# A change to a kernel

A Trainium2 kernel in Tile for eight cores. Each change is traced through the code before it is run; then its result is given, and at the end why.

## The inputs

From the reference program:

~~~python
D_MODEL = 1024
BATCH = 1
SEQ = 512
DEPTH = 1
N_META = 16
RET_HEADS = 4
RET_QK_HEAD = 128
RET_V_HEAD = 256
RET_CHUNK = 128
ROPE_BASE = 10000.0
HY_WIDTH = D_MODEL
HY_SHORT_CONV = 3
HY_EMB_DIM = 33
HY_FILTER_ORDER = 64
HY_FAST_DECAY_PCT = 0.3
HY_SLOW_DECAY_PCT = 1.5
HY_DECAY_TARGET = 1e-2
N_EXPERTS = 16
EC_CAPACITY = 2
D_FF_EXPERT = 2 * D_MODEL
RMS_EPS = 1e-6
RET_QK_W = RET_HEADS * RET_QK_HEAD
RET_V_W = RET_HEADS * RET_V_HEAD
IN_SPLITS = (RET_QK_W, RET_QK_W, RET_V_W, RET_V_W, 3 * HY_WIDTH, D_MODEL, D_MODEL)
IN_PROJ_W = sum(IN_SPLITS)
kernel_name = 'hybrid_retention_hyena_ecmoe_encoder'
~~~

The reference program's inputs, by name, type and shape, before any split over the cores:

~~~text
x: bfloat16 [1, 512, 1024]
meta_tokens: bfloat16 [16, 1024]
norm1_g: bfloat16 [1, 1024]
w_in: bfloat16 [1, 1024, 8192]
ret_decay_fwd: bfloat16 [1, 4]
ret_decay_bwd: bfloat16 [1, 4]
ret_head_norm_g: bfloat16 [1, 1024]
w_ret_out: bfloat16 [1, 1024, 1024]
hy_conv_w: bfloat16 [1, 3, 3072]
hy_conv_b: bfloat16 [1, 3072]
hy_filt_w1: bfloat16 [1, 33, 64]
hy_filt_b1: bfloat16 [1, 64]
hy_filt_w2: bfloat16 [1, 64, 64]
hy_filt_b2: bfloat16 [1, 64]
hy_filt_w3: bfloat16 [1, 64, 64]
hy_filt_b3: bfloat16 [1, 64]
hy_filt_freq: bfloat16 [1, 64]
hy_filt_w4: bfloat16 [1, 64, 2048]
hy_skip: bfloat16 [1, 1024]
w_hy_out: bfloat16 [1, 1024, 1024]
w_o: bfloat16 [1, 1024, 1024]
norm2_g: bfloat16 [1, 1024]
w_router: bfloat16 [1, 1024, 16]
w_exp_gate: bfloat16 [1, 16, 1024, 2048]
w_exp_up: bfloat16 [1, 16, 1024, 2048]
w_exp_down: bfloat16 [1, 16, 2048, 1024]
final_norm_g: bfloat16 [1024]
~~~

## The kernel

This version passes the check below.

~~~python
import contextlib
import math
import ml_dtypes
import numpy as np
import concourse.bass as bass
import concourse.tile as tile
from concourse import mybir
T = 528
D = 1024
NE = 16
CAP = 66
FF = 2048
NCORE = 8
EPS = 1e-6
BF = mybir.dt.bfloat16
F16 = mybir.dt.float16
F32 = mybir.dt.float32
ALU = mybir.AluOpType
ACTF = mybir.ActivationFunctionType
AX = mybir.AxisListType
C8 = ("core_a", "core_b", "hbm")
K_D = 0
K_CA = 5
K_SA = 10
K_CAN = 15
K_TOK = 20
K_INV = 25
K_MB = 30
K_MBV = 31
K_ID = 32
K_SEL = K_ID + 128
K_FE = K_SEL + 66
K_SGN = K_FE + 66
NCF = K_SGN + 1
NW1 = 5
NW2 = 9
MAGIC = 12582912.0
TWO_PI = 2.0 * math.pi
class Placed:
    def __init__(self, pool, order=(), base=0):
        self.pool, self.at, self.end = pool, {}, base
        for name, size in order:
            self.place(name, size)
    def place(self, key, size):
        self.at[key] = self.end
        self.end += (size + 31) // 32 * 32
    def tile(self, shape, dt, name, tag=None, bufs=1):
        key = tag or name
        size = int(np.prod(shape[1:])) * (4 if dt == F32 else 2)
        if key not in self.at:
            self.place(key, ((size + 31) // 32 * 32) * bufs)
        kw = dict(tag=tag) if tag else {}
        return self.pool.tile(list(shape), dt, name=name, bufs=bufs, offset=self.at[key], **kw)
def input_shard_spec():
    return {
        "w_ret_out": (None, None, C8),
        "w_hy_out": (None, None, C8),
        "w_o": (None, None, C8),
        "hy_skip": (None, C8),
        "w_router": (None, C8, None),
        "final_norm_g": (C8,),
        "w_exp_gate": (None, C8, None, None),
        "w_exp_up": (None, C8, None, None),
        "w_exp_down": (None, C8, None, None),
    }
def _tables():
    p = np.arange(128)
    t = np.arange(T, dtype=np.float64)
    tn = t / (T - 1)
    fr = np.linspace(1e-4, 15, 16)
    a2 = (2 * np.pi * t / T)[:, None] * fr[None, :]
    feat = np.concatenate([tn[:, None], np.cos(a2), -np.sin(a2)], -1).T
    cf = np.zeros((NCORE, 128, NCF), np.float32)
    for r in range(NCORE):
        for j in range(5):
            n = 128 * j + p
            th = np.pi * (2 * n + 1) / 1056
            sc = -2.0 / 1056 * (n < T)
            cf[r, :, K_CA + j] = np.cos(th / 2) * sc
            cf[r, :, K_SA + j] = np.sin(th / 2) * sc
            cf[r, :, K_CAN + j] = -np.cos(th / 2) * sc
            tok = 16 + n if j < 4 else p
            cf[r, :, K_TOK + j] = tok
            cf[r, :, K_D + j] = (r % 2) * 264.0
            if j == 4:
                cf[r, :, K_INV + j] = np.where(p < 16, 0.0, 10000.0)
        cf[r, :, K_MB] = math.log(128.0 ** -0.5)
        cf[r, :, K_MBV] = np.where(p < 16, math.log(128.0 ** -0.5), -30000.0)
        cf[r, :, K_ID:K_ID + 128] = np.eye(128)
        for i in range(50):
            cf[r, i, K_SEL + 16 + i] = 1.0
        for i in range(16):
            cf[r, (66 if r == 0 else 50) + i, K_SEL + i] = 1.0
        cf[r, :, K_SGN] = 1.0 - 2.0 * (p % 2)
        cf[r, 0:33, K_FE:K_FE + 66] = feat[:, 66 * r:66 * r + 66]
    inv = 10000.0 ** (-np.arange(64) / 64.0)
    ang = inv[:, None] * t[None, :]
    cos, sin = np.cos(ang), np.sin(ang)
    mx, mn = math.log(1e-2) / 0.3, math.log(1e-2) / 1.5
    deltas = np.abs(np.linspace(mn, mx, D))
    winp = np.zeros((640, D))
    winp[:T] = np.exp(-tn[:, None] * deltas[None, :])
    ch = np.zeros((NCORE, 128, 1056 + 640), np.float16)
    for r in range(NCORE):
        ch[r, :64, 0:T] = cos
        ch[r, 64:, 0:T] = cos
        ch[r, :64, T:2 * T] = sin
        ch[r, 64:, T:2 * T] = -sin
        ch[r, :, 1056:] = winp[:, r * 128:(r + 1) * 128].reshape(5, 128, 128).transpose(1, 0, 2).reshape(128, 640)
    k = np.arange(T)
    ph = np.pi * ((np.outer(2 * k + 1, 2 * k + 1)) % 4224) / 2112
    dft = (-np.cos(ph)).astype(np.float16)
    dft0 = np.ascontiguousarray(dft[:512].reshape(4, 128, T).transpose(1, 0, 2))
    dft1 = np.ascontiguousarray(dft[512:])
    return cf, ch, dft0, dft1
def kernel(tc: tile.TileContext, ins: dict, outs: list) -> None:
    nc = tc.nc
    G = [list(range(8))]
    pid = nc.partition_id()
    half = pid % 2
    head = pid // 2
    cf_np, ch_np, dft0_np, dft1_np = _tables()
    cf_d = nc.inline_tensor(cf_np, name="cfd")
    ch_d = nc.inline_tensor(ch_np, name="chd")
    dft0_d = nc.inline_tensor(dft0_np, name="dftd0")
    dft1_d = nc.inline_tensor(dft1_np, name="dftd1")
    V, S, P, TE = nc.vector, nc.scalar, nc.gpsimd, nc.tensor
    sync_dep = mybir.DependencyInfo(mybir.DependencyClass.Sync, mybir.DependencyReason.DATA)
    ET = mybir.EngineType
    with contextlib.ExitStack() as es:
        sb = es.enter_context(tc.sbuf_pool(name="sb", bufs=1))
        wp = es.enter_context(tc.sbuf_pool(name="wp", bufs=NW1))
        ps = es.enter_context(tc.psum_pool(name="ps", bufs=1))
        def big(name="big", bufs=3):
            return ps.tile([128, 2, 512], F32, tag="big", bufs=bufs, name=name)
        def flat(t):
            return t[:].rearrange("p a b -> p (a b)")
        def small(shape=(128, 512), dt=F32, name="small"):
            return ps.tile(list(shape), dt, tag="small", bufs=2, name=name)
        def warm(n, k=512, wmat=None):
            pw_ = small(name="warm")
            if wmat is None:
                wmat = wo[:].rearrange("p c f -> p (c f)")
            for _ in range(n):
                TE.matmul(pw_[:, 0:k], wmat[:, 0:128], wmat[:, 0:k], start=True, stop=True)
        def rsqrt(out, in_):
            S.activation(out, in_, ACTF.Ln)
            S.activation(out, out, ACTF.Exp, scale=-0.5)
        LNEXP, SILU = "natural_log_exp_and_others", "silu_and_others"
        evXF = sb.tile([128, 8, 8, 66], F16, name="evXF")
        hT = evXF[:].rearrange("p c r f -> p c (r f)")
        evFv = evXF[:].rearrange("p c r f -> p (c r f)")[:, 0:4160].rearrange("p (q r f) -> p q r f", q=4, r=8).bitcast(BF)
        evF = [evFv[:, j] for j in range(4)]
        evHD = sb.tile([64, 640], F16, name="evHD")
        evHDv = evHD[:, 0:T].rearrange("p (r f) -> p r f", r=8)
        evA = sb.tile([128, 8, 528], F16, name="evA")
        evBH = sb.tile([128, 8, 640], F16, name="evBH")
        evB = evBH[:, :, 0:528]
        evH = evBH[:].bitcast(BF)
        evH4 = sb.tile([128, 8, 128], BF, name="evH4")
        P.memset(evH4[:], 0.0)
        evM = sb.tile([128, 8, 528], F16, name="evM")
        evP = sb.tile([128, 8, 85], F32, name="evP")
        evG = sb.tile([CAP, 8, 4], F32, name="evG")
        evY0 = sb.tile([CAP, 8, 128], BF, name="evY0")
        evY1 = sb.tile([CAP, 8, 128], BF, name="evY1")
        area = es.enter_context(tc.sbuf_pool(name="area", bufs=1))
        cc = es.enter_context(tc.collective(
            replica_groups=G, sems=17,
            shared_outs=[evXF[:], evHDv, evA[:], evB[:, :, 0:272], evB[:, :, 272:T], evM[:, :, 0:272], evM[:, :, 272:T], evP[:], evH[:, :, 0:512], evH4[0:16], evG[:], evY0[:], evY1[:], *evF]))
        sems = cc.sems
        es.enter_context(tc.manual_schedule(engines={ET.PE, ET.Activation, ET.DVE, ET.Pool, ET.SP}))
        ea = Placed(area, (
            ("hx", 2048), ("xn", 2048), ("hxT", 1056), ("wu1", 2048), ("wkk", 2048), ("wq", 2048), ("wg", 4096),
            ("hTq", 4224), ("wu2", 2048), ("wv", 4096), ("ch", 3392), ("wu0", 2048), ("mk", 5280), ("xn2", 5280),
            ("v", 2560), ("PT", 2640), ("kT", 1056), ("qT", 528), ("sg", 2112), ("osq", 1056), ("rso", 1056), ("csq", 1056)))
        def allgather(ev, mine, i, pat="R p c f -> S p (R c) f"):
            cc.remote_dma_broadcast_einops(ev, mine, remote_sem=sems[i], repeat=pat)
            cc.wait_inc(sems[i], 16, acquire=[ev])
        S.preload_act_table_set(LNEXP)
        dft = ea.tile([128, 2, 5, 640], F16, name="dft")
        S.dma_start(out=dft[:, 0, 0:2, 0:T], in_=dft0_d[:, 0:2, :])
        hx = ea.tile([82, D], BF, name="hx")
        xin = ins["x"][0]
        nc.sync.dma_start(out=hx[0:50, :], in_=xin[bass.ds(pid * 66, 50), :])
        nc.sync.dma_start(out=hx[50:66, :], in_=xin[bass.ds(((pid + 6) % 7) * 66 + 50, 16), :])
        nc.sync.dma_start(out=hx[66:82, :], in_=ins["meta_tokens"][:, :])
        cf = sb.tile([128, NCF], F32, name="cf")
        nc.sync.dma_start(out=cf[:], in_=cf_d[bass.ds(pid, 1), :, :].rearrange("a p f -> (a p) f"))
        prm0 = ea.tile([32, 128], BF, name="prm0")
        V.memset(prm0[:], 0.0)
        prm = ea.tile([32, 128], BF, name="prm")
        V.memset(prm[:], 0.0)
        S.dma_start(out=prm0[0:8, :], in_=ins["norm1_g"][0].rearrange("(c p) -> c p", p=128))
        mlp = ea.tile([64, 192], BF, name="mlp")
        mlpb = ea.tile([64, 4], BF, name="mlpb")
        mk = ea.tile([128, 5, 264], F32, name="mk")
        mk2 = ea.tile([128, 5, 264], F32, name="mk2", tag="xn2")
        P.iota(mk[:, 0:4, :], pattern=[[-128, 4], [1, 264]], base=-16, channel_multiplier=-1, allow_small_or_imprecise_dtypes=True)
        P.iota(mk[:, 4, :], pattern=[[1, 264]], base=0, channel_multiplier=-1, allow_small_or_imprecise_dtypes=True)
        dec = ea.tile([128, 2], BF, name="dec")
        P.dma_start(out=dec[:, 0:1], in_=ins["ret_decay_fwd"][0:1, bass.ds(head, 1)].to_broadcast([128, 1]))
        P.dma_start(out=dec[:, 1:2], in_=ins["ret_decay_bwd"][0:1, bass.ds(head, 1)].to_broadcast([128, 1]))
        P.dma_start(out=mlp[0:33, 0:64], in_=ins["hy_filt_w1"][0])
        for i, n in ((0, "hy_filt_b1"), (3, "hy_filt_freq")):
            P.dma_start(out=mlpb[:, i:i + 1], in_=ins[n][0].rearrange("(p o) -> p o", o=1))
        win_t = ins["w_in"][0].rearrange("(c p) f -> p c f", p=128)
        hist = []
        def wdma(out, in_, depth=5):
            d = nc.sync.dma_start(out=out, in_=in_)
            if len(hist) >= depth:
                tc.add_manual_dep(d.ins, hist[-depth].ins.name, sync_dep, reason="pace")
            hist.append(d)
        def wload(name, off, n):
            t = ea.tile([128, 8, n], BF, name=name)
            wdma(t[:], win_t[:, :, off])
            return t
        wu = [None] * 3
        wu[1] = wload("wu1", bass.ds(pid * 128 + 4096, 128), 128)
        nc.sync.dma_start(out=mlp[:, 64:128], in_=ins["hy_filt_w2"][0])
        nc.sync.dma_start(out=mlp[:, 128:192], in_=ins["hy_filt_w3"][0])
        for i, n in ((1, "hy_filt_b2"), (2, "hy_filt_b3")):
            nc.sync.dma_start(out=mlpb[:, i:i + 1], in_=ins[n][0].rearrange("(p o) -> p o", o=1))
        wdma(dft[:, 0, 2:4, 0:T], dft0_d[:, 2:4, :])
        V.memset(evHD[:, T:640], 0.0)
        ones_b = sb.tile([128, 128], BF, name="ones_b")
        V.memset(ones_b[:], 1.0 / 256)
        id16 = ea.tile([128, 128], F16, name="id16")
        V.tensor_copy(id16[:], cf[:, K_ID:K_ID + 128])
        idb = ea.tile([32, 32], BF, name="idb")
        V.tensor_copy(idb[:], cf[0:32, K_ID:K_ID + 32])
        sel = ea.tile([82, 66], F16, name="sel")
        V.tensor_copy(sel[:], cf[0:82, K_SEL:K_SEL + 66])
        st = ea.tile([82, 4], F32, name="st")
        xn = ea.tile([82, D], F16, name="xn")
        S.activation(xn[:], hx[:], ACTF.Square, accum_out=st[:, 0:1])
        V.tensor_scalar(st[:, 1:2], st[:, 0:1], 1.0 / D, EPS, ALU.mult, ALU.add)
        rsqrt(st[:, 2:3], st[:, 1:2])
        pp = small([128, 1024], BF, name="pp")
        TE.transpose(pp[:, 0:32], prm0[:], idb[:])
        pf = sb.tile([128, 40], F32, name="pf")
        V.tensor_copy(pf[:, 0:8], pp[:, 0:8])
        V.tensor_scalar(xn[:], hx[:], st[:, 2:3], None, ALU.mult)
        hxT = ea.tile([128, 8, 66], F16, name="hxT")
        for hh in range(2):
            px = small(name="pxT")
            for c in range(4):
                TE.matmul(px[:, 66 * c:66 * c + 66], xn[:, 128 * (4 * hh + c):128 * (4 * hh + c) + 128], sel[:], start=True, stop=True)
            hx_op = V.tensor_tensor(hxT[:, 4 * hh:4 * hh + 4, :], px[:, 0:264].rearrange("p (c f) -> p c f", c=4),
                            pf[:, 4 * hh:4 * hh + 4].unsqueeze(2).to_broadcast([128, 4, 66]), ALU.mult)
        allgather(evXF[:], hxT[:], 0, "R p c f -> S p c R f")
        wg = wload("wg", bass.ds(head * 256 + 2048, 256), 256)
        tc.add_manual_dep(hist[-1].ins, hx_op.ins.name, sync_dep, reason="exchange first")
        nc.sync.dma_start(out=prm[8:17, :],
                          in_=ins["hy_conv_w"][0].rearrange("k (s f) -> (k s) f", s=3)[:, bass.ds(pid * 128, 128)])
        nc.sync.dma_start(out=prm[17:20, :], in_=ins["hy_conv_b"][0].rearrange("(s f) -> s f", s=3)[:, bass.ds(pid * 128, 128)])
        nc.sync.dma_start(out=prm[20:21, :], in_=ins["hy_skip"][:, :])
        nc.sync.dma_start(out=prm[21:22, :], in_=ins["norm2_g"][0:1, bass.ds(pid * 128, 128)])
        nc.sync.dma_start(out=prm[22:30, :], in_=ins["norm2_g"][0].rearrange("(c p) -> c p", p=128))
        retg = ea.tile([128, 2], BF, name="retg")
        P.dma_start(out=retg[:], in_=ins["ret_head_norm_g"][0, bass.ds(head * 256, 256)].rearrange("(p o) -> p o", o=2))
        w4 = ea.tile([64, 2, 128], BF, name="w4")
        wdma(w4[:], ins["hy_filt_w4"][0].rearrange("k (i f) -> k i f", i=2)[:, :, bass.ds(pid * 128, 128)])
        wkk = wload("wkk", bass.ds(head * 128 + 512, 128), 128)
        ch = ea.tile([128, 1696], F16, name="ch")
        wdma(ch[:], ch_d[bass.ds(pid, 1), :, :].rearrange("a p f -> (a p) f"))
        wq = wload("wq", bass.ds(head * 128, 128), 128)
        wu[2] = wload("wu2", bass.ds(pid * 128 + 5120, 128), 128)
        wv = wload("wv", bass.ds(head * 256 + 1024, 256), 256)
        wu[0] = wload("wu0", bass.ds(pid * 128 + 3072, 128), 128)
        cosk, sink, win = ch[:, 0:T], ch[:, T:2 * T], ch[:, 1056:1696]
        P.memset(dft[:, :, 0:4, T:640], 0.0)
        V.memset(dft[:, :, 4, :], 0.0)
        wdma(dft[0:16, 0, 4, 0:T], dft1_d[:, :])
        wro = sb.tile([128, 4, 2, 128], BF, name="wro")
        wdma(wro[:], ins["w_ret_out"][0].rearrange("(h p s) f -> p h s f", h=4, s=2))
        wga = wload("wga", bass.ds(pid * 128 + 6144, 128), 128)
        wgb = wload("wgb", bass.ds(pid * 128 + 7168, 128), 128)
        who = sb.tile([128, 8, 128], BF, name="who")
        wdma(who[:], ins["w_hy_out"][0].rearrange("(c p) f -> p c f", p=128))
        xo = sb.tile([128, 5, 128], BF, name="xo")
        V.memset(xo[:, 4, :], 0.0)
        wdma(xo[:, 0:4, :], xin.rearrange("(j p) f -> p j f", p=128)[:, :, bass.ds(pid * 128, 128)])
        P.dma_start(out=xo[0:16, 4, :], in_=ins["meta_tokens"][:, bass.ds(pid * 128, 128)])
        wo = sb.tile([128, 8, 128], BF, name="wo")
        wdma(wo[:], ins["w_o"][0].rearrange("(c p) f -> p c f", p=128))
        wrb = sb.tile([128, NE], BF, name="wrb")
        P.dma_start(out=wrb[:], in_=ins["w_router"][0])
        gfb = sb.tile([128, 128], BF, name="gfb")
        P.dma_start(out=gfb[:], in_=ins["final_norm_g"].rearrange("(o f) -> o f", o=1).to_broadcast([128, 128]))
        wgu = {}
        wdn = {}
        pieces = []
        for e in range(2):
            for f4 in range(4):
                pieces += [(e, f4, 0), (e, f4, 1)]
            for f4 in range(4):
                pieces.append((e, f4, 2))
        def wpiece(i, pool):
            e, f4, m = pieces[i]
            sh = [128, 8, 512] if m < 2 else [128, 4, 1024]
            t = area.tile(sh, BF, name="wa%d" % i, offset=8192 * pool) if isinstance(pool, int) else \
                pool.tile(sh, BF, tag="w", name="w")
            if m < 2:
                src = ins[("w_exp_gate", "w_exp_up")[m]][0, e].rearrange("(c p) f -> p c f", p=128)
                for hh in range(4):
                    wdma(t[:, 2 * hh:2 * hh + 2, :], src[:, 2 * hh:2 * hh + 2, 512 * f4:512 * f4 + 512], 4 if i < 12 else 6)
                wgu[e, f4, m] = t
            else:
                src = ins["w_exp_down"][0, e].rearrange("(c p) f -> p c f", p=128)
                for hh in range(4):
                    wdma(t[:, hh, :], src[:, 4 * f4 + hh, :], 4 if i < 12 else 6)
                wdn[e, f4] = t
        for i in range(NW1):
            wpiece(i, wp)
        V.tensor_scalar(mk[:], mk[:], cf[:, K_D:K_D + 1], None, ALU.add)
        lgt = ea.tile([128, 8], F32, name="lgt")
        V.tensor_copy(lgt[:, 0:2], dec[:])
        V.tensor_scalar(lgt[:, 2:4], lgt[:, 0:2], -1.0, None, ALU.mult)
        V.tensor_tensor(lgt[:, 2:4], lgt[:, 2:4], lgt[:, 0:2], ALU.min)
        S.activation(lgt[:, 4:6], lgt[:, 2:4], ACTF.Exp)
        S.activation(lgt[:, 4:6], lgt[:, 4:6], ACTF.Ln, bias=1.0)
        mlpf = ea.tile([64, 196], F32, name="mlpf")
        V.tensor_copy(mlpf[0:33, 0:64], mlp[0:33, 0:64])
        V.tensor_copy(mlpf[:, 192:196], mlpb[:])
        V.tensor_copy(mlpf[:, 64:192], mlp[:, 64:192])
        V.tensor_scalar(lgt[:, 2:4], lgt[:, 0:2], 0.0, None, ALU.min)
        V.tensor_tensor(lgt[:, 2:4], lgt[:, 2:4], lgt[:, 4:6], ALU.subtract)
        V.tensor_scalar(lgt[:, 3:4], lgt[:, 3:4], -1.0, None, ALU.mult)
        def win_cols(j):
            return slice(16 + 128 * j, 144 + 128 * j) if j < 4 else slice(0, 128)
        def proj(w, wsel=slice(0, 128)):
            f = flat(big("pj"))
            for a, b in ((0, 512), (512, T)):
                for c in range(8):
                    TE.matmul(f[:, a:b], w[:, c, wsel], hT[:, c, a:b], start=(c == 0), stop=(c == 7))
            return f
        S.preload_act_table_set(SILU)
        hd = cf[0:33, K_FE:K_FE + 66]
        hd3 = ea.tile([64, 1, 66], F16, name="hd3")
        def layer(l, hd):
            kdim = 64 if l else 33
            pm = small(name="pm")
            TE.matmul(pm[0:64, 0:66], mlpf[0:kdim, 64 * l:64 * l + 64], hd, start=True, stop=True)
            va = ea.tile([64, 66], F32, tag="mlpv", name="va", bufs=2)
            vn = ea.tile([64, 66], F32, tag="mlpn", name="vn", bufs=2)
            V.tensor_scalar(va[:], pm[0:64, 0:66], mlpf[:, 192 + l:193 + l], mlpf[:, 195:196], ALU.add, ALU.mult)
            V.tensor_scalar(vn[:], va[:], 1.0 / TWO_PI, MAGIC, ALU.mult, ALU.add)
            V.tensor_scalar(vn[:], vn[:], MAGIC, -TWO_PI, ALU.subtract, ALU.mult)
            V.tensor_tensor(va[:], va[:], vn[:], ALU.add)
            V.tensor_scalar(va[:], va[:], 3.1415925, -3.1415925, ALU.min, ALU.max)
            if l == 2:
                S.activation(hd3[:, 0, :], va[:], ACTF.Sin)
                return None
            hdt = ea.tile([64, 66], F32, tag="mlph", name="hdt", bufs=2)
            S.activation(hdt[:], va[:], ACTF.Sin)
            return hdt[:]
        hd1 = layer(0, hd)
        warm(14, 128, id16)
        V.tensor_scalar(mk2[:], mk[:], lgt[:, 3:4], None, ALU.mult)
        hTq = ea.tile([128, 8, 264], F16, name="hTq")
        V.tensor_copy(hTq[:], hT[:, :, bass.ds(half * 264, 264)])
        f1 = proj(wu[1])
        V.scalar_tensor_tensor(mk[:], mk[:], lgt[:, 2:3], mk2[:], ALU.mult, ALU.min)
        hd2 = layer(1, hd1)
        pp2 = small([128, 1024], BF, name="pp2")
        TE.transpose(pp2[:, 0:32], prm[:], idb[:])
        V.tensor_copy(pf[:, 8:32], pp2[:, 8:32])
        pft = pf[:, 8:20].rearrange("p (q s) -> p q s", s=3)
        V.tensor_scalar(pft[:, :, 0:2], pft[:, :, 0:2], 0.125, None, ALU.mult)
        V.tensor_copy(pf[:, 32:34], retg[:])
        V.tensor_scalar(pf[:, 32:34], pf[:, 32:34], 1.0 / 16, None, ALU.mult)
        uct = ea.tile([128, 3, T], F16, name="uct")
        uc = [uct[:, s, :] for s in range(3)]
        def conv(s, f):
            S.activation(uc[s], f[:, 0:T], ACTF.Identity, bias=pf[:, 17 + s:18 + s], scale=pf[:, 11 + s:12 + s])
            V.scalar_tensor_tensor(uc[s][:, 1:T], f[:, 0:T - 1], pf[:, 8 + s:9 + s], uc[s][:, 1:T], ALU.mult, ALU.add)
            V.scalar_tensor_tensor(uc[s][:, 0:T - 1], f[:, 1:T], pf[:, 14 + s:15 + s], uc[s][:, 0:T - 1], ALU.mult, ALU.add)
        sg = ea.tile([128, 2, 264], F32, name="sg")
        pg = big("pg")
        wg_s = wg[:].rearrange("p c (f s) -> p c s f", s=2)
        for s in range(2):
            for c in range(8):
                TE.matmul(pg[:, s, 0:264], wg_s[:, c, s, :], hTq[:, c, :], start=(c == 0), stop=(c == 7))
        layer(2, hd2)
        allgather(evHDv, hd3[:], 1)
        conv(1, f1)
        S.activation(sg[:], pg[:, :, 0:264], ACTF.Silu)
        S.preload_act_table_set(LNEXP)
        csq = ea.tile([128, 2, 264], F16, name="csq")
        V.tensor_copy(csq[:, 0, :], cosk[:, bass.ds(half * 264, 264)])
        V.tensor_copy(csq[:, 1, :], sink[:, bass.ds(half * 264, 264)])
        hw = ea.tile([128, 5, 2, 128], F16, name="hw")
        hpm = ea.tile([128, 5, 2, 128], F16, name="hpm")
        def filt(j):
            pm = flat(big("pw"))
            TE.matmul(pm[:, 0:256], evHD[:, 128 * j:128 * j + 128], w4[:].rearrange("p a b -> p (a b)"), start=True, stop=True)
            V.tensor_tensor(hw[:, j, :, :], pm[:, 0:256].rearrange("p (a b) -> p a b", a=2),
                            win[:, 128 * j:128 * j + 128].unsqueeze(1).to_broadcast([128, 2, 128]), ALU.mult)
        kT = ea.tile([128, T], F16, name="kT")
        qT = ea.tile([128, 264], F16, name="qT")
        rt = ea.tile([128, 4, T], F16, name="rt", tag="xn2")
        def rotate(dst, f, n, cos_, sin_, slot):
            t1 = rt[:, slot, :]
            t2 = rt[:, slot + 1, :]
            V.tensor_tensor(t1[:, 0:n], f[:, 0:n], cos_(slice(0, 128)), ALU.mult)
            V.tensor_tensor(t2[0:64, 0:n], f[64:128, 0:n], sin_(slice(64, 128)), ALU.mult)
            V.tensor_tensor(t2[64:128, 0:n], f[0:64, 0:n], sin_(slice(0, 64)), ALU.mult)
            V.tensor_tensor(dst, t1[:, 0:n], t2[:, 0:n], ALU.add)
        fk = proj(wkk)
        pq = big("pq")
        for c in range(8):
            TE.matmul(pq[:, 0, 0:264], wq[:, c, :], hTq[:, c, :], start=(c == 0), stop=(c == 7))
        rotate(kT[:], fk, T, lambda p: cosk[p, :], lambda p: sink[p, :], 0)
        f2 = proj(wu[2])
        rotate(qT[:], flat(pq), 264, lambda p: csq[p, 0, :], lambda p: csq[p, 1, :], 2)
        conv(2, f2)
        S.activation(mk[:, 0:4, :], mk[:, 0:4, :], ACTF.Exp, bias=cf[:, K_MB:K_MB + 1])
        S.activation(mk[:, 4, :], mk[:, 4, :], ACTF.Exp, bias=cf[:, K_MBV:K_MBV + 1])
        z = ea.tile([128, 640], F16, name="z")
        P.memset(z[:, T:640], 0.0)
        V.tensor_tensor(z[:, 0:T], uc[1], uc[2], ALU.mult)
        for j in range(5):
            m = slice(0, 128) if j < 4 else slice(0, 16)
            P.tensor_scalar(dft[m, 1, j, 0:T], dft[m, 0, j, 0:T][:, ::-1],
                            cf[m, K_SGN:K_SGN + 1], None, ALU.mult)
        v = ea.tile([128, 5, 256], F16, name="v")
        for j in range(5):
            pv_ = small(name="pv_")
            for c in range(8):
                TE.matmul(pv_[:, 0:256], hT[:, c, win_cols(j)], wv[:, c, :], start=(c == 0), stop=(c == 7))
            S.copy(v[:, j, :], pv_[:, 0:256])
            filt(j)
        PT = ea.tile([128, 5, 264], F16, name="PT")
        def scores(j):
            pS = small(name="pS")
            TE.matmul(pS[:, 0:264], kT[:, win_cols(j)], qT[:], start=True, stop=True)
            V.tensor_tensor(PT[:, j, :], pS[:, 0:264], mk[:, j, :], ALU.mult)
        scores(0)
        scores(1)
        f0 = proj(wu[0])
        scores(2)
        scores(3)
        pz = small([128, 1024], F16, name="pz")
        for j in range(5):
            TE.transpose(pz[:, 128 * j:128 * j + 128], z[:, 128 * j:128 * j + 128], id16[:])
        zT = ea.tile([128, 640], F16, name="zT")
        S.copy(zT[:], pz[:, 0:640])
        scores(4)
        V.memset(hw[0:1, 0, 1, :], 0.0)
        V.tensor_tensor(hpm[:, :, 0, :], hw[:, :, 0, :], hw[:, :, 1, :], ALU.add)
        V.tensor_tensor(hpm[:, :, 1, :], hw[:, :, 0, :], hw[:, :, 1, :], ALU.subtract)
        for s in range(2):
            V.tensor_scalar(sg[:, s, :], sg[:, s, :], pf[:, 32 + s:33 + s], None, ALU.mult)
        Gs = ea.tile([128, 2, 5, 128], F16, name="Gs")
        Zs = ea.tile([128, 2, 5, 128], F16, name="Zs")
        def zspec(w):
            f = flat(big("zf"))
            for kt in range(5):
                for j in range(5):
                    TE.matmul(f[:, 128 * kt:128 * kt + 128], dft[:, w, j, 128 * kt:128 * kt + 128],
                              zT[:, 128 * j:128 * j + 128], start=(j == 0), stop=(j == 4))
            S.copy(Zs[:, w, :, :], f[:, 0:640].rearrange("p (a b) -> p a b", a=5))
        po = big("po")
        v_s = v[:].rearrange("p j (f s) -> p j s f", s=2)
        for s in range(2):
            for j in range(5):
                TE.matmul(po[:, s, 0:264], v_s[:, j, s, :], PT[:, j, :], start=(j == 0), stop=(j == 4))
        osq = ea.tile([128, 2, 264], BF, name="osq")
        S.activation(osq[:], po[:, :, 0:264], ACTF.Square)
        V.tensor_tensor(sg[:], po[:, :, 0:264], sg[:], ALU.mult)
        zspec(0)
        pn = small(name="pn")
        for s in range(2):
            TE.matmul(pn[:, 0:264], ones_b[:], osq[:, s, :], start=(s == 0), stop=(s == 1))
        rso = ea.tile([128, 264], F32, name="rso")
        V.tensor_scalar(rso[:], pn[:, 0:264], EPS, None, ALU.add)
        rsqrt(rso[:], rso[:])
        At = sb.tile([128, 1, T], F16, name="At", tag="am")
        for s in range(2):
            V.tensor_tensor(At[:, 0, 264 * s:264 * s + 264], sg[:, s, :], rso[:], ALU.mult)
        allgather(evA[:], At[:], 2)
        def spectrum(kt):
            pc = small(name="pc")
            for w in range(2):
                for j in range(5):
                    TE.matmul(pc[:, 256 * w:256 * w + 256], dft[:, w, j, 128 * kt:128 * kt + 128],
                              hpm[:, j, :, :].rearrange("p a b -> p (a b)"), start=(j == 0), stop=(j == 4))
            t1 = ea.tile([128, 2, 128], F32, tag="gt", name="t1", bufs=2)
            S.activation(t1[:, 0, :], pc[:, 0:128], ACTF.Identity, scale=cf[:, K_CA + kt:K_CA + kt + 1])
            S.activation(t1[:, 1, :], pc[:, 128:256], ACTF.Identity, scale=cf[:, K_SA + kt:K_SA + kt + 1])
            V.scalar_tensor_tensor(Gs[:, 0, kt, :], pc[:, 256:384], cf[:, K_SA + kt:K_SA + kt + 1], t1[:, 0, :], ALU.mult, ALU.add)
            V.scalar_tensor_tensor(Gs[:, 1, kt, :], pc[:, 384:512], cf[:, K_CAN + kt:K_CAN + kt + 1], t1[:, 1, :], ALU.mult, ALU.add)
        Y = ea.tile([128, 2, 5, 128], F16, name="Y")
        tm = ea.tile([128, 4, 5, 128], F16, name="tm")
        zspec(1)
        for kt in range(5):
            spectrum(kt)
            if kt in (2, 4):
                a, b = (0, 3) if kt == 2 else (3, 5)
                V.tensor_tensor(tm[:, 0, a:b], Zs[:, 0, a:b], Gs[:, 0, a:b], ALU.mult)
                V.tensor_tensor(tm[:, 1, a:b], Zs[:, 0, a:b], Gs[:, 1, a:b], ALU.mult)
                V.tensor_tensor(tm[:, 2, a:b], Zs[:, 1, a:b], Gs[:, 1, a:b], ALU.mult)
                V.tensor_tensor(tm[:, 3, a:b], Zs[:, 1, a:b], Gs[:, 0, a:b], ALU.mult)
                V.tensor_tensor(Y[:, 0, a:b], tm[:, 0, a:b], tm[:, 2, a:b], ALU.add)
                V.tensor_tensor(Y[:, 1, a:b], tm[:, 3, a:b], tm[:, 1, a:b], ALU.subtract)
        conv(0, f0)
        ga = sb.tile([128, 2, T], F16, name="ga")
        S.preload_act_table_set(SILU)
        f = proj(wga)
        S.activation(ga[:, 0, :], f[:, 0:T], ACTF.Tanh, scale=0.5)
        Bt = sb.tile([128, 1, T], F16, name="Bt", tag="bf")
        bt = ea.tile([128, T], F16, name="bt")
        HV = ((0, 272), (272, T))
        for i, (a, b) in enumerate(HV):
            py = big("py")
            for w in range(2):
                for kt in range(5):
                    TE.matmul(py[:, 0, 0:b - a], Y[:, w, kt, :], dft[:, w, kt, a:b], start=(w == 0 and kt == 0), stop=(w == 1 and kt == 4))
            V.scalar_tensor_tensor(bt[:, a:b], z[:, a:b], pf[:, 20:21], py[:, 0, 0:b - a], ALU.mult, ALU.add)
            V.tensor_tensor(Bt[:, 0, a:b], bt[:, a:b], uc[0][:, a:b], ALU.mult)
            allgather(evB[:, :, a:b], Bt[:, :, a:b], (3, 12)[i])
        f = proj(wgb)
        S.activation(ga[:, 1, :], f[:, 0:T], ACTF.Tanh, scale=0.5)
        S.preload_act_table_set(LNEXP)
        for i, sc in enumerate((2.0, 8.0)):
            V.tensor_scalar(ga[:, i, :], ga[:, i, :], 0.5 * sc, 0.5 * sc, ALU.mult, ALU.add)
        ra = Placed(area, base=NW2 * 8192)
        la = Placed(area, base=NW2 * 8192)
        for i in range(NW1, 24):
            k = (i - NW1) % (NW1 + NW2)
            wpiece(i, wp if k >= NW2 else k)
        gav = ga[:].rearrange("p i (a b) -> p i a b", a=2)
        idx_b = sb.tile([128, 128], BF, name="idx_b")
        V.tensor_copy(idx_b[:], cf[:, K_ID:K_ID + 128])
        pa = big("pa")
        m1 = ra.tile([128, 2, 264], F32, name="m1", tag="m1")
        for s2 in range(2):
            for h in range(4):
                for s in range(2):
                    TE.matmul(pa[:, s2, 0:264], wro[:, h, s, :], evA[:, 2 * h + s2, 264 * s:264 * s + 264],
                              start=(h == 0 and s == 0), stop=(h == 3 and s == 1))
        V.tensor_tensor(m1[:], pa[:, :, 0:264], gav[:, 0], ALU.mult)
        Mt = sb.tile([128, 1, T], F16, name="Mt", tag="am")
        m2 = ra.tile([128, T], F32, name="m2", tag="m2")
        m1f = m1[:].rearrange("p a b -> p (a b)")
        for i, (a, b) in enumerate(HV):
            pb = small(name="pb")
            for c in range(8):
                TE.matmul(pb[:, 0:b - a], who[:, c, :], evB[:, c, a:b], start=(c == 0), stop=(c == 7))
            V.tensor_tensor(m2[:, a:b], pb[:, 0:b - a], ga[:, 1, a:b], ALU.mult)
            V.tensor_tensor(Mt[:, 0, a:b], m1f[:, a:b], m2[:, a:b], ALU.add)
            allgather(evM[:, :, a:b], Mt[:, :, a:b], (4, 13)[i])
        tokr = ra.tile([128, T], F32, name="tokr")
        P.iota(tokr[:, 0:512], pattern=[[1, 512]], base=16, channel_multiplier=0, allow_small_or_imprecise_dtypes=True)
        P.iota(tokr[:, 512:T], pattern=[[1, 16]], base=0, channel_multiplier=0, allow_small_or_imprecise_dtypes=True)
        i66 = ra.tile([128, CAP], F32, name="i66")
        P.iota(i66[:], pattern=[[1, CAP]], base=0, channel_multiplier=0, allow_small_or_imprecise_dtypes=True)
        tri = ra.tile([128, 128], F32, name="tri")
        V.tensor_scalar(tri[:], tokr[:, 0:128], cf[:, K_TOK:K_TOK + 1], None, ALU.is_gt)
        tx = sb.tile([CAP, 512], F16, name="tx")
        V.tensor_copy(tx[:], tokr[0:CAP, 0:512])
        wr = ra.tile([128, NE], F32, name="wr")
        V.tensor_scalar(wr[:], wrb[:], pf[:, 21:22], None, ALU.mult)
        one_b = ra.tile([128, 1], BF, name="one_b")
        V.memset(one_b[:], 1.0)
        C = ra.tile([128, 2, 5, T], BF, name="C")
        Dg = ra.tile([128, 2, 5, 128], BF, name="Dg")
        P.memset(C[:, :, 4, :], 0.0)
        P.memset(Dg[:, :, 4, :], 0.0)
        part = sb.tile([128, 1, 85], F32, name="part")
        P.memset(part[:], 0.0)
        tg = sb.tile([128, 5, 2, 2], F16, name="tg")
        for e in range(2):
            P.tensor_copy(tg[:, :, e, 0], cf[:, K_TOK:K_TOK + 5])
        pxo = small([128, 1024], BF, name="pxo")
        for j in range(5):
            TE.transpose(pxo[:, 128 * j:128 * j + 128], xo[:, j, :], idx_b[:])
        xoT = ra.tile([128, T], BF, name="xoT")
        V.tensor_copy(xoT[:, 0:256], pxo[:, 0:256])
        V.tensor_copy(xoT[:, 256:272], pxo[:, 512:T])
        V.tensor_copy(xoT[:, 272:T], pxo[:, 256:512])
        warm(6)
        h2T = ra.tile([128, T], F32, name="h2T", tag="m2")
        sqT = ra.tile([128, T], BF, name="sqT", tag="sqT")
        pl = small(name="pl")
        pht = [big("pht0"), big("pht1")]
        TC = (slice(0, 128), slice(128, 256), slice(272, 400), slice(400, T), slice(256, 272))
        for h_ in range(2):
            if h_ == 1:
                warm(4)
            for a, n, t0 in ((0, 256, 16), (256, 16, 0)) if h_ == 0 else ((0, 256, 272),):
                for c in range(8):
                    TE.matmul(pht[h_][:, 0, a:a + n], wo[:, c, :], evM[:, c, t0:t0 + n], start=(c == 0), stop=(c == 7))
        for h_, (a, b) in enumerate(HV):
            V.scalar_tensor_tensor(h2T[:, a:b], pht[h_][:, 0, 0:b - a], 8.0, xoT[:, a:b], ALU.mult, ALU.add)
            S.activation(sqT[:, a:b], h2T[:, a:b], ACTF.Square)
        for j in (0, 1, 4, 2, 3):
            n = 128 if j < 4 else 16
            TE.matmul(pl[0:n, 16 * j:16 * j + 16], h2T[:, TC[j]], wr[:], start=True, stop=True)
        for j in range(5):
            n = 128 if j < 4 else 16
            TE.matmul(pl[0:n, 80 + j:81 + j], sqT[:, TC[j]], one_b[:], start=True, stop=True)
        V.tensor_copy(part[:, 0, 0:64], pl[:, 0:64])
        V.tensor_copy(part[0:16, 0, 64:80], pl[0:16, 64:80])
        V.tensor_copy(part[:, 0, 80:84], pl[:, 80:84])
        V.tensor_copy(part[0:16, 0, 84:85], pl[0:16, 84:85])
        allgather(evP[:], part[:], 5)
        h2 = sb.tile([128, 5, 128], F32, name="h2")
        h2b = sb.tile([128, 1, 640], BF, name="h2b")
        def h2_tile(j):
            ph = big("ph")
            for c in range(8):
                TE.matmul(ph[:, 0, 0:128], evM[:, c, win_cols(j)], wo[:, c, :], start=(c == 0), stop=(c == 7))
            V.scalar_tensor_tensor(h2[:, j, :], ph[:, 0, 0:128], 8.0, xo[:, j, :], ALU.mult, ALU.add)
        for j in range(2):
            h2_tile(j)
        lg = ra.tile([128, 85], F32, name="lg")
        V.tensor_reduce(lg[:], evP[:].rearrange("p r f -> p f r"), AX.X, ALU.add)
        rs = sb.tile([128, 5], F32, name="rs")
        V.tensor_scalar(rs[:], lg[:, 80:85], 1.0 / D, EPS, ALU.mult, ALU.add)
        rsqrt(rs[:], rs[:])
        for j in range(2, 5):
            h2_tile(j)
        warm(13)
        l3 = lg[:, 0:80].rearrange("p (j e) -> p j e", j=5)
        sm = ra.tile([128, 3, 5], F32, name="sm")
        V.tensor_tensor(l3, l3, rs[:].unsqueeze(2).to_broadcast([128, 5, NE]), ALU.mult)
        V.tensor_reduce(sm[:, 0, :], l3, AX.X, ALU.max)
        V.tensor_tensor(l3, l3, sm[:, 0, :].unsqueeze(2).to_broadcast([128, 5, NE]), ALU.subtract)
        S.activation(l3, l3, ACTF.Exp)
        for j in range(5):
            S.activation(h2b[:, 0, 128 * j:128 * j + 128], h2[:, j, :], ACTF.Identity, scale=rs[:, j:j + 1])
        allgather(evH[:, :, 0:512], h2b[:, :, 0:512], 6)
        allgather(evH4[0:16], h2b[0:16, :, 512:640], 14)
        V.tensor_reduce(sm[:, 1, :], l3, AX.X, ALU.add)
        V.reciprocal(sm[:, 2, :], sm[:, 1, :])
        ao = sb.tile([128, 2, 5], F32, name="ao")
        V.tensor_tensor(ao[:], l3[:, :, bass.ds(pid * 2, 2)].rearrange("p j e -> p e j"),
                        sm[:, 2, :].unsqueeze(1).to_broadcast([128, 2, 5]), ALU.mult)
        abc = ra.tile([128, 2, T], F32, name="abc")
        P01 = sb.tile([128, 2, 5, CAP], BF, name="P01")
        rk = ra.tile([128, 2, 5], F32, name="rk")
        for e in range(2):
            pabf = flat(big("pab"))
            for j in range(5):
                o, n = (512 + 128 * j, 128) if j < 4 else (496, 16)
                TE.matmul(pabf[:, o:o + n], ao[:, e, j:j + 1].to_broadcast([128, 128]),
                          cf[:, K_ID:K_ID + n], start=True, stop=True)
            if e == 0:
                V.tensor_copy(abc[:, e, 0:264], pabf[:, 496:760])
                S.copy(abc[:, e, 264:T], pabf[:, 760:1024])
            else:
                S.copy(abc[:, e, :], pabf[:, 496:1024])
        S.preload_act_table_set(SILU)
        warm(5)
        def compare(e):
            for j in range(5):
                m, n = (slice(0, 128), 144 + 128 * j) if j < 4 else (slice(0, 16), 16)
                V.tensor_scalar(C[m, e, j, 0:n], abc[m, e, 0:n], ao[m, e, j:j + 1], None, ALU.is_lt)
                if n < T:
                    V.tensor_scalar(C[m, e, j, n:T], abc[m, e, n:T], ao[m, e, j:j + 1], None, ALU.is_le)
            for j in range(5):
                m, n = (slice(0, 128), 128) if j < 4 else (slice(0, 16), 16)
                V.scalar_tensor_tensor(Dg[m, e, j, 0:n], abc[m, e, win_cols(j)][:, 0:n], ao[m, e, j:j + 1],
                                       tri[m, 0:n], ALU.is_equal, ALU.mult)
        def rank(e):
            pr = small(name="pr")
            for j in range(5):
                for i in range(5):
                    TE.matmul(pr[:, i:i + 1], C[:, e, j, win_cols(i)], one_b[:], start=(j == 0 and i == 0), stop=False)
            for i in range(5):
                TE.matmul(pr[:, i:i + 1], Dg[:, e, i, :], one_b[:], start=False, stop=(i == 4))
            V.tensor_tensor(rk[:, e, :], pr[:, 0:5], cf[:, K_INV:K_INV + 5], ALU.add)
            V.tensor_tensor(P01[:, e], i66[:].unsqueeze(1).to_broadcast([128, 5, CAP]),
                            rk[:, e, :].unsqueeze(2).to_broadcast([128, 5, CAP]), ALU.is_equal)
        xe = sb.tile([128, 2, 8, CAP], BF, name="xe")
        def gather(e):
            for hh in range(2):
                px = small(name="px")
                for c in range(4):
                    for j in range(5):
                        TE.matmul(px[:, CAP * c:CAP * c + CAP], (evH[:, 4 * hh + c, 128 * j:128 * j + 128] if j < 4 else evH4[:, 4 * hh + c, :]), P01[:, e, j, :],
                                  start=(j == 0), stop=(j == 4))
                V.tensor_tensor(xe[:, e, 4 * hh:4 * hh + 4, :], px[:, 0:264].rearrange("p (c f) -> p c f", c=4),
                                pf[:, 22 + 4 * hh:26 + 4 * hh].unsqueeze(2).to_broadcast([128, 4, CAP]), ALU.mult)
        compare(0)
        rank(0)
        gather(0)
        idg = sb.tile([CAP, 1, 4], F32, name="idg")
        def index():
            pi = small(name="pi")
            V.tensor_copy(tg[:, :, :, 1].rearrange("p j e -> p e j"), ao[:])
            for e in range(2):
                for j in range(5):
                    TE.matmul(pi[0:CAP, 2 * e:2 * e + 2], P01[:, e, j, :], tg[:, j, e, :], start=(j == 0), stop=(j == 4))
            V.tensor_copy(idg[:, 0, :], pi[0:CAP, 0:4])
            allgather(evG[:], idg[:], 7)
        evMf = evM[:].rearrange("p r f -> p (r f)")
        hids = [evMf[:, 1056 * e:1056 * e + 1056].bitcast(BF).rearrange("p (a b) -> p a b", a=16) for e in range(2)]
        sls = [evMf[:, 2112 + 528 * i:2640 + 528 * i].bitcast(F32) for i in range(2)]
        def gate_up(e, f4):
            hid = hids[e]
            pgu = big("pgu")
            for m in range(2):
                w = wgu[e, f4, m]
                for f in range(4):
                    for c in range(8):
                        TE.matmul(pgu[:, m, CAP * f:CAP * f + CAP], w[:, c, 128 * f:128 * f + 128], xe[:, e, c, :],
                                  start=(c == 0), stop=(c == 7))
            sl = sls[f4 % 2]
            S.activation(sl, pgu[:, 0, 0:264], ACTF.Silu)
            V.tensor_tensor(hid[:, 4 * f4:4 * f4 + 4, :].rearrange("p a b -> p (a b)"), sl, pgu[:, 1, 0:264], ALU.mult)
        compare(1)
        gate_up(0, 0)
        gate_up(0, 1)
        rank(1)
        gate_up(0, 2)
        gather(1)
        gate_up(0, 3)
        PgT = la.tile([CAP, 16, 512], BF, name="PgT")
        def onehot(i):
            r, e = divmod(i, 2)
            V.tensor_scalar(PgT[:, i, :], tx[:], evG[:, r, 2 * e:2 * e + 1], evG[:, r, 2 * e + 1:2 * e + 2],
                            ALU.is_equal, ALU.mult)
        h3 = la.tile([128, 4, 128], F32, name="h3")
        def combine(e, ev, pacc, j):
            for r in range(8):
                TE.matmul(pacc, PgT[:, 2 * r + e, 128 * j:128 * j + 128], ev[:, r, :], start=(r == 0), stop=(r == 7))
        for e in range(2):
            hid = hids[e]
            if e == 1:
                for f4 in range(1, 4):
                    gate_up(1, f4)
            if e == 1:
                S.preload_act_table_set(LNEXP)
            ye = la.tile([CAP, 8, 128], BF, name="ye%d" % e)
            if e == 0:
                pye = big("pye")
                for n in range(8):
                    if n == 4:
                        index()
                    for f in range(16):
                        TE.matmul(pye[:, n // 4, CAP * (n % 4):CAP * (n % 4) + CAP], wdn[e, f // 4][:, f % 4, 128 * n:128 * n + 128],
                                  hid[:, f, :], start=(f == 0), stop=(f == 15))
                yT = la.tile([128, 8, CAP], BF, name="yT")
                V.tensor_copy(yT[:, 0:4, :].rearrange("p a b -> p (a b)"), pye[:, 0, 0:264])
                S.copy(yT[:, 4:8, :].rearrange("p a b -> p (a b)"), pye[:, 1, 0:264])
                gate_up(1, 0)
                ptr = small([128, 1024], BF, name="ptr")
                for n in range(8):
                    TE.transpose(ptr[0:CAP, 128 * n:128 * n + 128], yT[:, n, :], idx_b[:])
                V.tensor_copy(ye[:].rearrange("p a b -> p (a b)"), ptr[0:CAP, :])
                for i in range(16):
                    onehot(i)
            else:
                pye = big("pye")
                for f4 in range(3):
                    for f in range(4):
                        for n in range(8):
                            TE.matmul(pye[:, n // 4, CAP * (n % 4):CAP * (n % 4) + CAP], wdn[e, f4][:, f, 128 * n:128 * n + 128],
                                      hid[:, 4 * f4 + f, :], start=(f4 == 0 and f == 0 and n % 4 == 0), stop=(f4 == 2 and f == 3 and n % 4 == 3))
                    if f4 == 0:
                        for j in range(4):
                            pacc = small(name="pacc")
                            combine(0, evY0, pacc[:, 0:128], j)
                            V.tensor_tensor(h3[:, j, :], pacc[:, 0:128], h2[:, j, :], ALU.add)
                yT = la.tile([128, 8, CAP], BF, name="yT1")
                V.tensor_copy(yT[:, 0:4, :].rearrange("p a b -> p (a b)"), pye[:, 0, 0:264])
                S.copy(yT[:, 4:8, :].rearrange("p a b -> p (a b)"), pye[:, 1, 0:264])
                pyn = [big("pyn0"), big("pyn1")]
                for f in range(4):
                    for n in range(2):
                        TE.matmul(pyn[n][0:CAP, 0, :], hid[:, 12 + f, :], wdn[e, 3][:, f, 512 * n:512 * n + 512],
                                  start=(f == 0), stop=(f == 3))
                    if f == 1:
                        for n in range(8):
                            TE.matmul(pyn[n // 4][0:CAP, 0, 128 * (n % 4):128 * (n % 4) + 128], yT[:, n, :], idx_b[:],
                                      start=False, stop=False)
                V.tensor_copy(ye[:, 0:4, :].rearrange("p a b -> p (a b)"), pyn[0][0:CAP, 0, :])
                S.copy(ye[:, 4:8, :].rearrange("p a b -> p (a b)"), pyn[1][0:CAP, 0, :])
            ev = (evY0, evY1)[e]
            cc.remote_dma_broadcast_einops(ev[:], ye[:], remote_sem=sems[8 + e], rearrange="R p S d -> S p R d")
            cc.wait_inc(sems[8 + e], 16, acquire=[ev[:]])
        warm(8)
        fin = sb.tile([128, 4, 130], BF, name="fin", tag="bf")
        fss = sb.tile([128, 4], F32, name="fss")
        junk4 = la.tile([128, 128], F32, name="junk4")
        fs = la.tile([128, 4, 4], F32, name="fs")
        ot = evA[:].rearrange("p r f -> p (r f)")[:, 0:4 * D].rearrange("p (j f) -> p j f", j=4).bitcast(BF)
        for j in range(4):
            pacc = small(name="pacc")
            combine(1, evY1, pacc[:, 0:128], j)
            V.tensor_tensor(h3[:, j, :], pacc[:, 0:128], h3[:, j, :], ALU.add)
            S.activation(junk4[:], h3[:, j, :], ACTF.Square, accum_out=fss[:, j:j + 1])
            V.tensor_tensor(fin[:, j, 0:128], h3[:, j, :], gfb[:], ALU.mult)
            V.tensor_copy(fin[:, j, 128:129], fss[:, j:j + 1])
            V.tensor_tensor(fin[:, j, 129:130], fss[:, j:j + 1], fin[:, j, 128:129], ALU.subtract)
            allgather(evF[j], fin[:, j:j + 1, :], (10, 11, 15, 16)[j])
        for j in range(4):
            V.tensor_reduce(fs[:, j, 0:1], evF[j][:, :, 128:130], AX.XY, ALU.add)
            V.tensor_scalar(fs[:, j, 1:2], fs[:, j, 0:1], 1.0 / D, EPS, ALU.mult, ALU.add)
            rsqrt(fs[:, j, 1:2], fs[:, j, 1:2])
        for j in range(4):
            V.tensor_scalar(ot[:, j, :].rearrange("p (r d) -> p r d", r=8), evF[j][:, :, 0:128],
                            fs[:, j, 1:2], None, ALU.mult)
            (nc.sync, S)[j % 2].dma_start(out=outs[0][0, 128 * j:128 * j + 128, :], in_=ot[:, j, :])
~~~

## The check

Each version is built for the chip and then run in the instruction-level simulator with its race detector on. The run must end, and the outputs must be finite and agree with the reference within bounds. A version can fail by a data race, a semaphore race, a deadlock, NaN or inf, wrong values, a read of memory that it has not written, or a refusal by the build. The simulator fills memory that was never written with NaN and refuses most reads of bytes that still belong to an earlier tile. Tile gives a tile its slot at its first write; tiles of one tag take their slots in the order in which the code first writes them, while other ready work may be reordered; a deadlock over slots is found when the kernel is built. The race detector takes semaphore waits and drains, with what follows from them, as order. Queue order serves between TensorE's matmuls and transposes, except in the row-tile case below; on another engine it does not order a compute instruction's write after an earlier compute instruction's read, whatever the distance. It also counts as data races, when nothing orders them, two engines on one PSUM bank and 32-partition quadrant, reads included; two matmuls from different row tiles of one tiling mode into one bank and quadrant; and two Pool instructions in which different Q7 cores both read or both write the same 16 partitions, the cores being counted from each operand's start partition. A wait on an engine's compute instruction covers its earlier compute instructions. Most reads of SBUF or PSUM bytes last written under another tensor's name are refused, padding included.

## Change 1, to the kernel above

~~~diff
--- before.py
+++ after.py
@@ -309,7 +309,11 @@
             else:
                 src = ins["w_exp_down"][0, e].rearrange("(c p) f -> p c f", p=128)
                 for hh in range(4):
-                    wdma(t[:, hh, :], src[:, 4 * f4 + hh, :], 4 if i < 12 else 6)
+                    if i == 23 and hh == 3:
+                        for n in range(2):
+                            wdma(t[:, hh, 512 * n:512 * n + 512], src[:, 4 * f4 + hh, 512 * n:512 * n + 512], 6)
+                    else:
+                        wdma(t[:, hh, :], src[:, 4 * f4 + hh, :], 4 if i < 12 else 6)
                 wdn[e, f4] = t
         for i in range(NW1):
             wpiece(i, wp)
@@ -777,31 +781,31 @@
                         for n in range(8):
                             TE.matmul(pyn[n // 4][0:CAP, 0, 128 * (n % 4):128 * (n % 4) + 128], yT[:, n, :], idx_b[:],
                                       start=False, stop=False)
-                V.tensor_copy(ye[:, 0:4, :].rearrange("p a b -> p (a b)"), pyn[0][0:CAP, 0, :])
-                S.copy(ye[:, 4:8, :].rearrange("p a b -> p (a b)"), pyn[1][0:CAP, 0, :])
+                yf = ye[:].rearrange("p a b -> p (a b)")
+                S.copy(yf[:, 0:512], pyn[0][0:CAP, 0, :])
+                V.tensor_copy(yf[:, 512:752], pyn[1][0:CAP, 0, 0:240])
+                S.copy(yf[:, 752:1024], pyn[1][0:CAP, 0, 240:512])
             ev = (evY0, evY1)[e]
             cc.remote_dma_broadcast_einops(ev[:], ye[:], remote_sem=sems[8 + e], rearrange="R p S d -> S p R d")
             cc.wait_inc(sems[8 + e], 16, acquire=[ev[:]])
         warm(8)
         fin = sb.tile([128, 4, 130], BF, name="fin", tag="bf")
-        fss = sb.tile([128, 4], F32, name="fss")
         junk4 = la.tile([128, 128], F32, name="junk4")
         fs = la.tile([128, 4, 4], F32, name="fs")
+        V.memset(fs[:], EPS)
         ot = evA[:].rearrange("p r f -> p (r f)")[:, 0:4 * D].rearrange("p (j f) -> p j f", j=4).bitcast(BF)
         for j in range(4):
             pacc = small(name="pacc")
             combine(1, evY1, pacc[:, 0:128], j)
             V.tensor_tensor(h3[:, j, :], pacc[:, 0:128], h3[:, j, :], ALU.add)
-            S.activation(junk4[:], h3[:, j, :], ACTF.Square, accum_out=fss[:, j:j + 1])
+            S.activation(junk4[:], h3[:, j, :], ACTF.Square, accum_out=fin[:, j, 128:130].bitcast(F32))
             V.tensor_tensor(fin[:, j, 0:128], h3[:, j, :], gfb[:], ALU.mult)
-            V.tensor_copy(fin[:, j, 128:129], fss[:, j:j + 1])
-            V.tensor_tensor(fin[:, j, 129:130], fss[:, j:j + 1], fin[:, j, 128:129], ALU.subtract)
             allgather(evF[j], fin[:, j:j + 1, :], (10, 11, 15, 16)[j])
         for j in range(4):
-            V.tensor_reduce(fs[:, j, 0:1], evF[j][:, :, 128:130], AX.XY, ALU.add)
-            V.tensor_scalar(fs[:, j, 1:2], fs[:, j, 0:1], 1.0 / D, EPS, ALU.mult, ALU.add)
-            rsqrt(fs[:, j, 1:2], fs[:, j, 1:2])
-        for j in range(4):
+            S.activation(junk4[:, 0:8], evF[j][:, :, 128:130].bitcast(F32).rearrange("p r o -> p (r o)"), ACTF.Identity,
+                         accum_out=fs[:, j, 0:1])
+            S.activation(fs[:, j, 1:2], fs[:, j, 0:1], ACTF.Ln, scale=1.0 / D, bias=fs[:, 0, 3:4])
+            S.activation(fs[:, j, 1:2], fs[:, j, 1:2], ACTF.Exp, scale=-0.5)
             V.tensor_scalar(ot[:, j, :].rearrange("p (r d) -> p r d", r=8), evF[j][:, :, 0:128],
                             fs[:, j, 1:2], None, ALU.mult)
-            (nc.sync, S)[j % 2].dma_start(out=outs[0][0, 128 * j:128 * j + 128, :], in_=ot[:, j, :])
+            nc.sync.dma_start(out=outs[0][0, 128 * j:128 * j + 128, :], in_=ot[:, j, :])
~~~

### Trace

1. The diff, hunk by hunk.
- `wpiece`: for `i == 23 and hh == 3`, one load of `t[:, 3, :]` becomes two 512-column loads, each through `wdma` with depth 6.
- Evacuation of `pyn` for e=1: ScalarE takes `pyn[0]` whole. `pyn[1]` is shared, VectorE columns 0:240 and ScalarE columns 240:512, into `ye` through `yf`.
- `fss` goes. `fs` is filled with EPS by VectorE. The Square accumulator goes into `fin[:, j, 128:130].bitcast(F32)`. The two bf16 high/low writes go.
- Final loop: an Identity ACTIVATE with `accum_out=fs[:, j, 0:1]` replaces the reduce, Ln carries scale and bias, the two j loops merge, and all four output DMAs go on `nc.sync`.

2. Split load. Piece 23 is e=1, f4=3, m=2, with `sh = [128, 4, 1024]`. The old load covered `t[:, 3, 0:1024]`. The new n=0 covers 0:512 and n=1 covers 512:1024, with source columns equal to destination columns and source row 4*3+3 = 15. All bytes are written once. `hist` grows by one at its very end, and no `wdma` follows piece 23, so no later pacing edge shifts. The second half depends on `hist[-6]`, an earlier load. The reader is `wdn[e, 3][:, f, 512 * n:512 * n + 512]`, which at f=3 uses exactly one half per n. Closed.

3. Evacuation coverage. 512 + 240 + 272 = 1024, and columns 240:512 of `pyn[1]` are 272 wide. `ye` is `[CAP, 8, 128]`, so `yf` is a contiguous 1024-column view. `ye` is SBUF bf16, read by the broadcast through `ye[:]`, after all three writers. Coverage closes.

4. Is `pyn[1]` a PSUM collision? `pyn[1][0:CAP, 0, :]` is one 2 KiB bank, quadrants 0 to 2. VectorE and ScalarE both read it, and the Trainium skill, in its PSUM page, says that read against read on one bank and quadrant collides. So the two need an order. Tile serialises any two engines' accesses to one bank within a tensor, and both are accesses to the tile `pyn1`. The kernel already relies on this: `V.tensor_copy(abc[:, e, 0:264], pabf[:, 496:760])` reaches columns 512:760 of bank 1, and `S.copy(abc[:, e, 264:T], pabf[:, 760:1024])` reads the same bank. So ScalarE's second copy waits for VectorE. VectorE's copy waits only for TensorE, so there is no cycle: the order is S on `pyn[0]`, V on `pyn[1]`, S on the rest. Correct, though ordered rather than parallel.

5. Accumulator into `fin`. Row j starts at element 130j, and the accumulator at 130j+128, that is byte 260j+256: 256, 516, 776, 1036. All are multiples of 4, and the tile takes 1040 bytes. Two bf16 become one fp32, shape `[128, 1]`, and the partition pitch 520 bf16 becomes 260 fp32. The element-alignment rule of the Trainium skill, in its SBUF page, is met. `fin` has tag "bf" and takes the slot of `Bt`, whose last readers are the broadcasts 3 and 12. The first write of `fin` is now ScalarE's and not VectorE's, but the slot is handed over with the same release.

6. Writers and readers of `fin`. In trip j=0, S writes bytes 256:260 and V writes 0:256, then the broadcast reads 0:260. In trip 3, S writes 1036:1040, V 780:1036, and the broadcast reads 780:1040. The bytes of different trips do not touch, so no write falls on a row a previous broadcast is still reading. Every byte sent has a writer, under the name `fin`.

7. Does the accumulator start clean? `st[:, 0:1]` was accumulated into unwritten bytes in `S.activation(xn[:], hx[:], ACTF.Square, accum_out=st[:, 0:1])`, so the result overwrites. The EPS in `fs[:, j, 0:1]` does not enter the sum, and would be negligible beside the square sums if it did.

8. The fp32 sum travels as two bf16 elements. Is it altered? The broadcast goes from a bf16 tile to a bf16 view, no cast, so bytes are copied. The low half is arbitrary bits and may, for roughly one value in 256, look like a bf16 NaN. No engine computes on it as bf16: `evF[j][:, :, 0:128]` stops short and the only other read is `.bitcast(F32)`. Whether the simulator inspects a copy's payload for NaN is not shown, and a byte copy gives it no arithmetic to do. This stays a small risk.

9. Reading `evF[j][:, :, 128:130].bitcast(F32)`. The start is 2080j + 260r + 256 bytes, a multiple of 4. The partition pitch 4224 F16 gives 2112 fp32, and r steps 65 fp32. The shape is `[128, 8, 1]`, and `"p r o -> p (r o)"` gives eight elements at step 65, one free dimension, since o has count 1. It is expressible as an access pattern. The output `junk4[:, 0:8]` is 8 wide. The arrival order comes from `cc.wait_inc(sems[i], 16, acquire=[ev])` on `evF[j]`, which a ScalarE reader meets as the VectorE reader did.

10. `fs`. It is placed in `la`: PgT at 73728, h3 90112, ye0 92160, yT 94208, ye1 95264, yT1 97312, junk4 98368, fs 98880. In `ra`, `abc` spans 96608 to 100832, so `fs` lies over `abc`. Its last readers are in `compare(1)`, long before. The new first write, `V.memset(fs[:], EPS)`, takes the bytes with the release of `abc`, as the removed first write did. The memset fills all 16 columns, so `fs[:, 0, 3:4]` is written before being read as bias, and nothing rewrites column 3.

11. ScalarE chain. Identity accumulates into `fs[:, j, 0:1]`, Ln reads it, Exp reads Ln's result in place. The Trainium skill, in its VectorE page, warns that a ScalarE accumulator used at once is stale without a semaphore. Tile tracks the read-after-write and emits the wait; `rsqrt` is already such a chain. Ln computes ln(sum/1024 + EPS), Exp with -0.5 gives the inverse root: the same formula. The bias is a `[128, 1]` fp32 pointer, legal. LNEXP was preloaded before the e=1 down projection. `junk4` is only written by ScalarE.

12. Output. V writes `ot[:, j, :]` from `fs[:, j, 1:2]` after Exp, and `nc.sync` sends it. All four exchanges were issued in the previous loop, so an SP queue waiting for j=0 holds back nothing another core needs. Removing `fss` leaves no reader of it.

13. Weighing. The riskiest new access is ScalarE's read of `pyn[1]` beside VectorE's. Tile's same-bank ordering closes it, and the `abc` copies show the same pair. What is left is the bf16 transport of fp32 bits and the size-1 merge, neither of which shows a fault. A pass is forecast.

Verdict before the run: it passes the check (chance of passing: 77 in 100).

### Result

The version produced NaN or inf.

~~~text
concourse.bass_interp.WorkerFailure: Worker process crashed during simulation: 1 (exit code 1), 2 (exit code 1), 3 (exit code 1), 4 (exit code 1), 5 (exit code 1), 6 (exit code 1), 7 (exit code 1), 8 (exit code 1)
Worker 1 raised bass_rust.NonfiniteError: fin_2243 has 1 nan elements, 0.006009615384615385%
(The other workers' errors are in this exception's `raised`, and on stderr.)
~~~

## Trying a fix

Step 8 named this risk. Worker 1's one nan element in fin_2243, 0.0060096%, is 1 of 128*130 = 16640 bf16 elements of one row's broadcast. The exchange must carry fp32 words: there the finite high half decides. Both ends therefore need F32 views.

~~~diff
--- before.py
+++ after.py
@@ -152,4 +152,6 @@
         evFv = evXF[:].rearrange("p c r f -> p (c r f)")[:, 0:4160].rearrange("p (q r f) -> p q r f", q=4, r=8).bitcast(BF)
         evF = [evFv[:, j] for j in range(4)]
+        evWv = evXF[:].rearrange("p c r f -> p (c r f)")[:, 0:4160].bitcast(F32).rearrange("p (q r f) -> p q r f", q=4, r=8)
+        evW = [evWv[:, j] for j in range(4)]
         evHD = sb.tile([64, 640], F16, name="evHD")
         evHDv = evHD[:, 0:T].rearrange("p (r f) -> p r f", r=8)
@@ -168,5 +170,5 @@
         cc = es.enter_context(tc.collective(
             replica_groups=G, sems=17,
-            shared_outs=[evXF[:], evHDv, evA[:], evB[:, :, 0:272], evB[:, :, 272:T], evM[:, :, 0:272], evM[:, :, 272:T], evP[:], evH[:, :, 0:512], evH4[0:16], evG[:], evY0[:], evY1[:], *evF]))
+            shared_outs=[evXF[:], evHDv, evA[:], evB[:, :, 0:272], evB[:, :, 272:T], evM[:, :, 0:272], evM[:, :, 272:T], evP[:], evH[:, :, 0:512], evH4[0:16], evG[:], evY0[:], evY1[:], *evW]))
         sems = cc.sems
         es.enter_context(tc.manual_schedule(engines={ET.PE, ET.Activation, ET.DVE, ET.Pool, ET.SP}))
@@ -801,5 +803,5 @@
             S.activation(junk4[:], h3[:, j, :], ACTF.Square, accum_out=fin[:, j, 128:130].bitcast(F32))
             V.tensor_tensor(fin[:, j, 0:128], h3[:, j, :], gfb[:], ALU.mult)
-            allgather(evF[j], fin[:, j:j + 1, :], (10, 11, 15, 16)[j])
+            allgather(evW[j], fin[:, j:j + 1, :].bitcast(F32), (10, 11, 15, 16)[j])
         for j in range(4):
             S.activation(junk4[:, 0:8], evF[j][:, :, 128:130].bitcast(F32).rearrange("p r o -> p (r o)"), ACTF.Identity,
~~~

Row j starts at byte 260j, so 130 bf16 make exactly 65 fp32, and 4160 F16 make 2080 = 4*8*65. Each packed pair has a finite bf16 or the finite sum's high half on top, so no word is NaN. Bytes, tile names and semaphores stay. The new risk is that the F32 view of the shared F16 buffer, or its reads through bf16 views, is handled differently; evM's views already mix dtypes. Chance of passing: 86 in 100.

The patched version passed the check.

The run confirms that fp32 views of the sent row and its receive buffer pass the check; it was not run on a chip. The patch only quiets the check: the same bytes travel in the same order, and nothing is given up. "The exchange must carry fp32 words" is too strong: the two bf16 numbers that the kernel sent before the change also pass. The `shared_outs` hunk was not tested alone and is not proven necessary.

## Why change 1 failed

The simulator's finiteness check judges the source of a byte-copy broadcast like this one under the dtype of its view, although the transfer computes nothing: the run that changed only views bears this out. Arbitrary 16-bit patterns are bf16 NaNs in 254 of 65536 cases, and infinities in two more. Before the change, both elements sent beside the row were bf16 values that VectorE had computed from `fss`, so no raw low half was sent.

On a chip only the checker objects: the transfer is a byte copy without a cast, and the sum is read back as fp32.

The trace in hindsight. Step 8 reached the place and then weighed it wrongly. It noted that the low half "may, for roughly one value in 256, look like a bf16 NaN", and settled this with "a byte copy gives it no arithmetic to do". That assumed the check follows arithmetic, while the check's text lists "NaN or inf" as a failure kind of its own, and step 8 itself had said that it was not shown whether a copy's payload is inspected. The rate was never multiplied out: 128 partitions, 4 rows and 8 cores give 4096 sums, so about 16 non-finite low halves are expected in one run. Treating this as "a small risk" was the error; if transfers are inspected as bf16, failure is near certain. Step 13 repeated the error: it called ScalarE's read of `pyn[1]` the riskiest new access and said that the bf16 transport shows no fault.

The removed lines were a clue: `V.tensor_copy(fin[:, j, 128:129], fss[:, j:j + 1])` and the following subtract sent the sum as two proper bf16 numbers.

Step 4's bank order was not contradicted, since the patched version, with the same copies, passed.

To carry over. When fp32 bits are packed into a bf16 tile, check the dtype under which every transfer sees them, and multiply the chance of a NaN pattern (about 1 in 256 for arbitrary low halves) by the number of words sent.
